# A change to a kernel

A Trainium2 kernel in raw Bass. Each change is traced through the code before it is run; then its result is given, and at the end why.

## The inputs

From the reference program:

~~~python
D_MODEL = 1024
BATCH = 1
SEQ = 512
DEPTH = 2
D_FF = 2816
MLSTM_HEADS = 4
MLSTM_HEAD_DIM = 64
MLSTM_WIDTH = MLSTM_HEADS * MLSTM_HEAD_DIM
MLSTM_CHUNK = 64
SSM_HEADS = 8
SSM_HEAD_DIM = 64
SSM_WIDTH = SSM_HEADS * SSM_HEAD_DIM
SSM_STATE = 128
SSM_GROUPS = 2
SSM_CONV = 4
SSM_CONV_DIM = SSM_WIDTH + 2 * SSM_GROUPS * SSM_STATE
SSM_CHUNK = 128
DIFF_HEADS = 4
DIFF_QK_DIM = 32
DIFF_V_DIM = 64
DIFF_WIDTH = DIFF_HEADS * DIFF_V_DIM
Q_BLOCK = 128
REL_BUCKETS = 32
REL_MAX_DIST = 128
D_MIX = MLSTM_WIDTH + SSM_WIDTH + DIFF_WIDTH
IN_SPLIT_SIZES = (MLSTM_WIDTH, MLSTM_WIDTH, MLSTM_WIDTH, MLSTM_WIDTH, MLSTM_HEADS, MLSTM_HEADS,
                  SSM_WIDTH, SSM_CONV_DIM, SSM_HEADS,
                  2 * DIFF_HEADS * DIFF_QK_DIM, 2 * DIFF_HEADS * DIFF_QK_DIM, DIFF_WIDTH)
D_IN = sum(IN_SPLIT_SIZES)
NORM_EPS = 1e-6
DEPTH_2 = 1
GRID_W = 64
CTX_LEN = 256
MIX_WIDTH = D_MODEL
DN_WIDTH = MIX_WIDTH // 2
DN_HEADS = 4
DN_HEAD_DIM = DN_WIDTH // DN_HEADS
def setup_inputs(seed=0):
    out = dict(first_inputs(seed))
    for name, value in second_inputs(seed + 1).items():
        if name != "x":
            out[name + "_2"] = value
    return out
def setup_inputs(seed=0):
    import zlib
    import numpy as np
    out = dict(_drawn_inputs(seed))
    spreads = {}
    factors = {'ssm_conv_b': 5.277,
     'ctx_2': 6.973,
     'c_ctx_2': 8.0,
     'b_mod_2': 8.0,
     'norm1_2': 8.0,
     'norm2_2': 8.0,
     'a_log_2': 3.73,
     'dn_norm_2': 8.0,
     'pool_scale_2': 4.297,
     'norm_f_2': 2.827}
    for name, (base, spread) in spreads.items():
        noise = np.random.default_rng([zlib.crc32(name.encode()), seed]).standard_normal(out[name].shape)
        drawn = base * np.exp(spread * noise) if base else spread * noise
        out[name] = __import__('jax').numpy.asarray(drawn.astype(out[name].dtype))
    for name, factor in factors.items():
        out[name] = (out[name] * factor).astype(out[name].dtype)
    return out
~~~

## The kernel

This version passes the check below. Parts that the changes do not touch are left out, as marked.

~~~python
import math
import numpy as np
import concourse.bass as bass
import concourse.mybir as mybir
from concourse.alu_op_type import AluOpType as ALU
F32 = mybir.dt.float32
FR = mybir.dt.float32r
U32 = mybir.dt.uint32
ACT = mybir.ActivationFunctionType
AX = mybir.AxisListType.X
T = 512
D = 1024
# ... lines 13 to 20 left out
SLOT = 2048
CONSTS = ["ident", "one", "b32", "GE", "GT", "LE", "LT", "NEGU", "I2"]
def const_arrays():
# ... lines 24 to 36 left out
    oh = ((bucket[None, :] == np.arange(32)[:, None]) & (rel >= 0)[None, :]).astype(np.float32)
# ... lines 38 to 51 left out
    return k, oh, neg.astype(np.float32), np.ascontiguousarray(box), np.tile(inv.reshape(1, 2048), (128, 1)).astype(np.float32)
# ... lines 53 to 55 left out
ROWS = [(f"{n}{l}", w) for l in range(2) for n, w in
# ... lines 57 to 59 left out
    out, at = {}, 0
# ... lines 61 to 67 left out
    def tick(self, key, by=1):
        self.n += by
        assert self.value.setdefault(key, self.n) == self.n, key
        return self.sem, by
    def at(self, key):
        return self.sem, (self.value.get(key, 1) if self.k.counting else self.value[key])
class Part:
    def __init__(self, count, name):
        self.count, self.name = count, name
    def tick(self, key, by=1):
        return self.count.tick((self.name, key), by)
    def at(self, key):
        return self.count.at((self.name, key))
# ... lines 81 to 83 left out
    def wait_ge(self, *points):
        for sem, v in points:
            if self.seen.get(sem.name, 0) < v:
                self.seen[sem.name] = v
                self.h.wait_ge(sem, v)
# ... lines 89 to 91 left out
class Ring:
    def __init__(self, k, name, slots, before=None):
        self.slots, self.count, self.released = slots, 0, {}
        self.landed = [k.count(f"{name}{i}") for i in range(len(slots))]
        self.before = before or {}
# ... lines 97 to 99 left out
    def place(self, n):
        return n % len(self.slots)
    def last(self, n):
        return n - len(self.slots)
    def free(self, e, n):
        i = self.place(n)
        if n >= len(self.slots):
            for c, key in self.released.get(self.last(n), ()):
                e.wait_ge(c.at(key))
        else:
            for c, key in self.before.get(i, ()):
                e.wait_ge(c.at(key))
    def load(self, e, n, src, w=SLOT):
        i = self.place(n)
        self.free(e, n)
        e.h.dma_start(self.slots[i][:, 0:w], src).then_inc(*self.landed[i].tick(n, 16))
    def at(self, n):
        return self.landed[self.place(n)].at(n)
    def slot(self, n, w=SLOT):
        return self.slots[self.place(n)][:, 0:w]
# ... lines 120 to 127 stand in the diff
    def joined(self, k, a, b):
        a, b = self.slots[a], self.slots[b]
        at = [k.where[x[0].tensor.name] + x[0].offset for x in (a, b)]
        return len(a) == len(b) == 1 and at[0] + SLOT == at[1]
    def place(self, n):
        m = n - len(self.slots)
        return n if m < 0 else self.turns[m % len(self.turns)]
    def last(self, n):
        m = n - len(self.slots)
        return self.turns[m] if m < len(self.turns) else n - len(self.turns)
    def load(self, e, n, src):
        i, c = self.place(n), 0
        self.free(e, n)
        for part in self.slots[i]:
            w = part.shape[1]
            e.h.dma_start(part, src[:, c:c + w]).then_inc(*self.landed[i].tick(n if c + w == SLOT else (n, c), 16))
            c += w
    def load_two(self, e, n, src, whole=True):
        i = self.place(n)
        if n >= len(self.slots) and i in self.wide:
            if not whole:
                for x in range(2):
                    self.free(e, n + x)
                    c = slice(x * SLOT, x * SLOT + SLOT)
                    e.h.dma_start(self.wide[i][:, c], src[:, c]).then_inc(*self.landed[self.place(n + x)].tick(n + x, 16))
                return
            self.free(e, n)
            self.free(e, n + 1)
            e.h.dma_start(self.wide[i], src).then_inc(*self.landed[i].tick(n, 16))
            self.both[n + 1] = n
        else:
            self.load(e, n, src[:, 0:SLOT])
            self.load(e, n + 1, src[:, SLOT:2 * SLOT])
# ... lines 161 to 179 stand in the diff
            if a in self.wide:
                c += 4 * (n & 1)
                return self.wide[a][:, c * 512:c * 512 + 512]
        for part in self.slots[self.place(n)]:
            if c * 512 < part.shape[1]:
                return part[:, c * 512:c * 512 + 512]
            c -= part.shape[1] // 512
def mm(e, out, l, r, start=True, stop=True):
    return e.h.matmul(out, l, r, start=start, stop=stop)
# ... lines 189 to 192 left out
def tt(e, out, a, b, op):
    return e.h.tensor_tensor(out, a, b, op)
# ... lines 195 to 198 left out
def stt(e, out, a, s, b, op0, op1):
    return e.h.scalar_tensor_tensor(out, a, s, b, op0, op1)
def act(e, out, a, f, bias=0.0, scale=1.0, acc=None):
    if acc is not None:
        return e.h.activation(out, a, f, bias=bias, scale=scale, accum_out=acc)
    return e.h.activation(out, a, f, bias=bias, scale=scale)
def v3(ap, a):
    return ap.rearrange("p (a b) -> p a b", a=a)
# ... lines 207 to 218 left out
class Kernel:
    def __init__(self, nc, A, out_x):
        self.nc, self.A, self.out_x, self.counting = nc, A, out_x, True
# ... lines 222 to 224 left out
        self.bank = [nc.alloc_psum_tensor(f"ps{i}", [128, 512], F32) for i in range(8)]
        al = self.al
        self.ring = Ring(self, "w_landed", [al(SLOT) for _ in range(NSLOT)])
# ... lines 228 to 235 left out
        self.rows = self.rowsf[:, 0:rn]
        self.MOD = v3(al(96), 48)
        self.A1, self.A2, self.Ac = al(8), al(8), al(8)
        self.ms, self.warm = al(8), al(8)
        self.sw = v3(self.fr(al(1024)), 32)
        self.swh, self.swl = self.sw[:, :, 0:16], self.sw[:, :, 16:32]
        self.xT = v3(al(4096), 8)
# ... lines 243 to 248 left out
        self.two = [al(512), al(512)]
# ... lines 250 to 260 left out
    def count(self, name):
        if name not in self.counts:
            self.counts[name] = Count(self.nc, name, self)
        return self.counts[name]
    def at(self, a, n, dt=F32):
        h = self.nc.alloc_sbuf_tensor_at(f"b{self.nbuf}", [128, n], dt, offset=MEM_AT + 4 * a)
        self.nbuf += 1
        self.where[h.name] = a
        return h[:, :]
# ... lines 270 to 276 left out
    def reset(self, to=None):
# ... lines 278 to 280 left out
    def parts(self, hi, lo, n=512):
        h, l = v3(self.fr(hi), 8), v3(self.fr(lo), 8)
        return lambda k: (h[:, k, 0:n], l[:, k, 0:n])
    def col(self, n, i=0, w=1):
        return self.cols[:, self.coff[n][0] + i:self.coff[n][0] + i + w]
    def row(self, n):
# ... lines 287 to 295 left out
        self.P, self.S, self.V, self.G = (Part(k.count(f"{kind}_{n}"), name) for n in ("sums", "acts", "vecs", "pools"))
        self.ends = []
        self.two, self.nacc, self.rstd = k.two, k.nacc, k.rstd
# ... lines 299 to 308 left out
    def __init__(self, kind, n, half, src, tag, nf=8):
        self.kind, self.n, self.half, self.src, self.tag, self.nf = kind, n, half, src, tag, nf
class Dense(Stage):
    after, presplit = None, False
# ... lines 313 to 316 left out
    def add(self, kind, src, w, tag, nf=8):
# ... lines 318 to 330 left out
    def first(self):
# ... lines 332 to 353 left out
        hi, lo, src = self.views(i)
# ... lines 355 to 362 left out
        hi, lo, src = self.views(i)
# ... lines 364 to 373 left out
    def fm_pe(self, e, i, bank, n, src, ready, order=range(8)):
# ... lines 375 to 381 left out
    def tok_pe(self, e, i, bank, src, ready, tiles=(0, 1)):
# ... lines 383 to 404 left out
    def stat_dve(self, e, k, src):
        if k == 0:
            return
        acc = self.nacc[:, 0:src.shape[1]]
# ... lines 409 to 435 left out
    def scale_act(self, e, bank, n, dst, full=None):
# ... lines 437 to 444 left out
    def scale_dve(self, e, n, src, dst, scale_col, shift_col=None, full=None, behind=()):
# ... lines 446 to 480 left out
        e.h.tensor_copy(self.small_in()[0:32, 0:n], bank[0:32, 0:n]).then_inc(*self.V.tick("small"))
# ... lines 482 to 502 left out
    def act(self, e):
        k, A, after = self.k, self.k.A, self.after
        e.h.dma_start(k.cols, A["cols"]).then_inc(*self.dma["cols"].tick(0, 16))
        for i in range(4):
            e.h.dma_start(k.xT[:, 2 * i:2 * i + 2, :], v3(A["xt"], 8)[:, 2 * i:2 * i + 2, :]).then_inc(*self.dx[i].tick(0, 16))
        e.h.dma_start(k.kst, A["k_const"]).then_inc(*self.dma["k_const"].tick(0, 16))
        e.wait_ge(self.V.at("warm"))
        act(e, k.warm[:, 2:3], k.warm[:, 0:1], ACT.Copy)
        after.split_act(e, 0)
        e.wait_ge(self.dma["cols"].at(0))
        for c in range(8):
            after.pre_act(e, c)
        after.split_act(e, 2)
        after.split_act(e, 1)
        for c in range(8):
            self.stat_act(e, c, k.xT[:, c, :], self.x_there(c))
        yield
    def dve(self, e):
        k, after = self.k, self.after
# ... lines 522 to 535 left out
        self.oh, self.rb, self.neg = al(640), al(4), al(640)
# ... lines 537 to 567 left out
        k, B = self.k, self.k.bank
# ... lines 569 to 580 left out
    def act(self, e, name, i):
        k, A = self.k, self.k.A
        if name == "small":
            e.wait_ge(self.dma["smallw"].at(0))
            e.h.copy(k.swh, v3(self.smw, 32)).then_inc(*self.S.tick("swh"))
        elif name == "silu":
            e.wait_ge(self.dma["crow"].at(0))
            act(e, self.tmp, self.crow, ACT.Tanh, scale=0.5).then_inc(*self.S.tick("tanh"))
        elif name == "MOD":
            self.consts(e)
# ... lines 591 to 645 left out
        self.raw, self.cn, self.ctmp, self.tile0, self.dst, self.scale = raw, n, tmp, tile0, dst, scale
# ... lines 647 to 707 left out
class Delta(Stage):
# ... lines 709 to 711 left out
    def __init__(self, k, name, nt, kT, Kt, Vt, qT, ab, O, groups, parts, al, host=None):
        super().__init__(k, "delta", name)
        self.ready, self.after = host is None, None
# ... lines 715 to 719 left out
        part = lambda a: [a[:, 128 * q:128 * q + 128] for q in range(m)]
# ... lines 721 to 731 left out
        self.B = k.bank[8 - m:]
        self.last = "state" if qT is None else "out"
# ... lines 734 to 737 left out
    def steps(self):
        for name in self.SETUP[4:] if self.ready else self.SETUP:
            yield name, 0
        made = False
        for r in range(len(self.rounds)):
            for n in ("ex", *self.NAMES) if r == 0 else self.NAMES:
                first = r == 0 and n == "ex" and not made
                made = made or first
# ... lines 746 to 768 left out
    def act(self, e, *step):
        return self.act_step(e, *step) if step else self.run(e, self.act_step, self.after and self.after.early_act)
# ... lines 771 to 794 left out
    def cs(self, step, j):
        return slice(self.tile(step, j) * 128, self.tile(step, j) * 128 + 128)
    def half(self, j):
        return (0, 64) if j < 4 else (64, 0)
    def pe_step(self, e, name, r):
        k, P, S, V, G, K = self.k, self.P, self.S, self.V, self.G, self.k.K
# ... lines 801 to 817 left out
        for j in J if name not in self.SETUP else ():
# ... lines 819 to 830 left out
            elif name == "kk":
                kh = self.kT[:, j % 4, self.cs(s, j)]
# ... lines 833 to 900 left out
        P, S, V = self.P, self.S, self.V
        R = (slice(0, 64), slice(64, 128))
        (L, M), (B, C) = ([x[j % self.m] for j in pair] for x in (self.LB, self.B))
        I, lo = self.AI[pair[0] % self.m // 2], 64 if lev < 4 else 128
# ... lines 905 to 922 left out
        k, P, S, V = self.k, self.P, self.S, self.V
# ... lines 924 to 985 left out
    def weights(self, e, r, j, part):
        K, s = self.k.K, self.rounds[r][0]
        if r:
            e.wait_ge(self.P.at((*self.old(r, j), "ex")))
        ts(e, self.XB[j % self.m], K["GT"] if j < 4 else K["LT"], self.sc(self.x, s, j), ALU.mult).then_inc(
            *part.tick((s, j, "XB")))
    def dve_step(self, e, name, r):
        k, P, S, V, G, K = self.k, self.P, self.S, self.V, self.G, self.k.K
# ... lines 994 to 1087 left out
        k, S, G = self.k, self.S, self.G
# ... lines 1089 to 1137 left out
        self.two, self.rstd = [al(256), al(256)], al(256)
        self.nacc = self.rstd
        self.vT = v3(al(4 * 256), 4)
# ... lines 1141 to 1164 left out
        src, dst = (self.kT, self.Kt) if m < 2 else (self.vT, self.Vt)
# ... lines 1166 to 1171 left out
        k, P, S, V, B = self.k, self.P, self.S, self.V, self.k.bank
# ... lines 1173 to 1198 left out
    def act(self, e, name, i):
        k, P, S, V, B = self.k, self.P, self.S, self.V, self.k.bank
        if name == "load":
            e.h.dma_start(self.cT, v3(k.A["ctxt"], 8)).then_inc(*self.dma.tick(0, 16))
        elif name == "stat":
            self.stat_act(e, i, self.cT[:, i, :], self.dma.at(0))
        elif name == "norm":
            self.norm_act(e, B[6], 256)
        elif name == "scale":
            e.wait_ge(V.at(("unshifted", i)))
            act(e, self.hp(i)[0], self.two[i % 2], ACT.Identity, k.MOD[:, i, 1:2]).then_inc(*S.tick(("nhi", i)))
        elif name == "item":
            self.put_act(e, i, self.bank(i), self.host.P.at(("sum", self.at_item[i])))
        elif name == "conv":
            self.conv_act(e, i)
        elif name == "root":
            self.croot_act(e, 0)
        elif name == "turn" and i % 2:
            e.wait_ge(P.at(("turn", i)))
            e.h.copy(self.turn(i)[1], B[4 + i][:, :]).then_inc(*S.tick(("turn", i)))
    def dve(self, e, name, i):
        k, P, S, V, B = self.k, self.P, self.S, self.V, self.k.bank
# ... lines 1221 to 1307 left out
    def place(self, i):
        return self.mine.index(i)
# ... lines 1310 to 1318 left out
        late = 3 if self.before.name == "start" else 1
# ... lines 1320 to 1342 left out
        k, P, S, V = self.k, self.P, self.S, self.V
# ... lines 1344 to 1373 left out
    def act(self, e):
        k, P, S, V = self.k, self.P, self.S, self.V
        self.enter(e)
        for name, i in self.steps():
            if name == "guest":
                self.guest.act(e, *i)
                yield
                continue
            tag = self.items[min(i, len(self.items) - 1)].tag
            if name == "split":
                self.split_act(e, i)
            elif name == "nsplit":
                self.after.split_act(e, i)
            elif name == "norm":
                self.norm_act(e, k.bank[7], 512)
            elif name == "read" and tag[0] == "item":
                self.guest.act(e, *tag)
            elif name == "read" and tag[0] == "up":
                f = tag[1]
                grp = self.group(f)
                t, g = k.two[f % 2], self.g[f % 2]
                e.wait_ge(V.at(("g", f)))
                if f >= 2:
                    e.wait_ge(V.at(("alo", f - 2)))
                act(e, t, g, ACT.Tanh, scale=0.5).then_inc(*S.tick(("tanh", f)))
                e.wait_ge(V.at(("both", f)))
                if grp:
                    e.wait_ge(P.at(("sum", self.index["down", grp - 1, 7])))
                e.h.copy(self.ahi[:, f - self.f0[grp], :], t).then_inc(*S.tick(("ahi", f)))
            elif name == "read" and tag[0] == "down" and tag[1] == 3:
                d = tag[2]
                if self.pre_next:
                    self.after.pre_act(e, d)
                self.stat_act(e, d, k.xT[:, d, :], V.at(tag))
            yield
    def dve(self, e):
        k, P, S, V = self.k, self.P, self.S, self.V
# ... lines 1411 to 1453 left out
class Mixer(Dense):
# ... lines 1455 to 1491 left out
        self.both = [v3(cut(2112, 260), 4), v3(cut(2624, 260), 4)]
# ... lines 1493 to 1506 left out
        for kind, name, first, n in (("fm", "xbc", 2, 4), ("fm", "qk", 0, 2), ("tok", "V1", 8, 1), ("fm", "dqk", 6, 2),
                                     ("tok", "dv", 12, 1), ("tok", "z", 10, 2), ("tok", "mo", 9, 1)):
# ... lines 1509 to 1714 left out
        k, P, S, V, G, K, B = self.k, self.P, self.S, self.V, self.G, self.k.K, self.k.bank
# ... lines 1716 to 1943 left out
        k, P, S, V, B = self.k, self.P, self.S, self.V, self.k.bank
# ... lines 1945 to 1977 left out
        P, S, V, B = self.P, self.S, self.V, self.k.bank
# ... lines 1979 to 1996 left out
        P, S, V, B = self.P, self.S, self.V, self.k.bank
# ... lines 1998 to 2018 left out
        k, P, S, V, G, B = self.k, self.P, self.S, self.V, self.G, self.k.bank
# ... lines 2020 to 2192 left out
    def dve(self, e):
        k, P, S, V, K, B, G = self.k, self.P, self.S, self.V, self.k.K, self.k.bank, self.G
        self.enter(e)
        for name, i in self.steps():
# ... lines 2197 to 2353 left out
                e.h.tensor_copy(self.St[:, 0, :], self.wide(0)).then_inc(*V.tick(("S", i, 1)))
# ... lines 2355 to 2372 left out
            elif name == "sroot":
                ms = self.sms
# ... lines 2375 to 2396 left out
    def rms_dve(self, e, i, Y, ms, which, there):
        V, S, l = self.V, self.S, self.l
        ms = v3(ms, 4)
# ... lines 2400 to 2405 left out
            e.h.tensor_reduce(ms, sq, AX, ALU.add).then_inc(*V.tick((which, "sum")))
# ... lines 2407 to 2421 left out
        k, V, G, S = self.k, self.V, self.G, self.S
# ... lines 2423 to 2480 left out
        k, S, V = self.k, self.S, self.V
# ... lines 2482 to 2489 left out
        S, V = self.S, self.V
# ... lines 2491 to 2494 left out
        k, P, S, V, B = self.k, self.P, self.S, self.V, self.k.bank
# ... lines 2496 to 2518 left out
class Mixer2(Conv):
# ... lines 2520 to 2528 left out
        self.vT = self.O = v3(vTf, 4)
# ... lines 2530 to 2633 left out
    def box_pe(self, e, g, bank, bx):
        wide = sorted(range(4), key=lambda t: self.reach(g, t).start - self.reach(g, t).stop)
        for part in (self.uhi4, self.ulo4):
            for t in wide:
                first = part is self.uhi4 and t == wide[0]
# ... lines 2639 to 2649 left out
        src, dst = (self.kT, self.Kt) if m < 4 else (self.vT, self.Vt)
        return [src[:, i, t * 128:t * 128 + 128] for i in range(4)], dst[:, t, :]
    def pe(self, e):
        k, P, S, V, B = self.k, self.P, self.S, self.V, self.k.bank
# ... lines 2654 to 2727 left out
        k, P, S, V, B = self.k, self.P, self.S, self.V, self.k.bank
# ... lines 2729 to 2775 left out
        k, P, S, V, B = self.k, self.P, self.S, self.V, self.k.bank
# ... lines 2777 to 2833 left out
class MixerOut(Dense):
# ... lines 2835 to 2837 left out
        self.ms = k.oms
        at = k.where[m.O.tensor.name]
# ... lines 2840 to 2885 left out
    def mean_dve(self, e, t):
        c = self.rooted(t)
        ms = self.ms[:, c]
# ... lines 2889 to 2892 left out
    def root_act(self, e, t):
        ms = self.ms[:, self.rooted(t)]
# ... lines 2895 to 2931 left out
    def part_pe(self, e, i, order, start, stop):
        hi, lo, _ = self.views(i)
        e.wait_ge(self.lower(i).at(("lo", i)))
        for c in order:
            e.wait_ge((self.V if c < 4 else self.G).at(("ylo", c)))
# ... lines 2937 to 2942 left out
        k, P, S, V, B = self.k, self.P, self.S, self.V, self.k.bank
# ... lines 2944 to 2971 left out
    def act(self, e):
        k, P, S, V, B = self.k, self.P, self.S, self.V, self.k.bank
        for t in (0, 3):
            self.square_act(e, t)
        for t in (0, 3):
            self.root_act(e, t)
        self.enter(e)
        e.h.dma_start(self.wr, v3(k.A["smallw"][:, 384:512], 8)).then_inc(*self.dma.tick(0, 16))
        for c in range(4):
            e.wait_ge(P.at(("turn", c)))
            e.h.copy(self.op(c)[0], B[c][:, :]).then_inc(*S.tick(("yhi", c)))
        e.wait_ge(S.at(("ssq", 15)))
        for i in range(8):
            self.stat_act(e, i, k.xT[:, i, :], V.at(("x", i)))
            if i == 7:
                act(e, k.warm[:, 3:4], k.warm[:, 0:1], ACT.Sqrt)
            act(e, self.xw[:, i, :], k.xT[:, i, :], ACT.Copy, scale=k.A2[:, i:i + 1]).then_inc(*S.tick(("xw", i)))
            if i + 3 < 8:
                self.split_act(e, i + 3)
        yield
    def dve(self, e):
        k, P, S, V, B = self.k, self.P, self.S, self.V, self.k.bank
# ... lines 2994 to 2997 left out
        for c in range(4):
            e.wait_ge(S.at(("yhi", c)))
            tt(e, self.op(c)[1], B[c][:, :], self.op(c)[0].bitcast(F32), ALU.subtract).then_inc(*V.tick(("ylo", c)))
        for i in range(8):
# ... lines 3002 to 3007 left out
            if i == 0:
# ... lines 3009 to 3013 left out
                e.h.tensor_reduce(self.wsum, self.wrs.rearrange("p a b -> p b a"), AX, ALU.add).then_inc(*V.tick("wsum"))
# ... lines 3015 to 3018 left out
class Experts(Dense):
    def __init__(self, k, m):
        super().__init__(k, "exp", "exp")
        al = k.al
        at = k.where[k.units.tensor.name]
# ... lines 3024 to 3027 left out
        self.ex = [al(512), al(512)]
        self.wk = [x[0:32, 0:256] for x in self.ex]
        self.vals, self.vT, self.ixf, self.idxf, self.iot = al(64), al(8), al(8), al(64), al(512)
# ... lines 3031 to 3035 left out
        later_a = al(2048)
# ... lines 3037 to 3042 left out
        self.hid, self.hidT = al(1024), v3(al(1024), 8)
        later_b = al(2048)
# ... lines 3045 to 3054 stand in the diff
            [tables, states[:, 512:1024]], [k.rowsf[:, 0:SLOT]], [inner], [span(k.sw, 1024), k.rstd, states[:, 0:512]]] + [
            [a] for a in (*k.ring.slots, k.b4f, worn, *half(k.hTf), yef, later_a, *half(htf), later_b, k.early)]
        self.idx, self.ixT = k.memu[:, 0:64], k.memu[:, 64:72]
        self.dma = {n: k.count(f"d_{n}") for n in ("h",)}
        self.gat = [k.count(f"gather{i}") for i in range(8)]
# ... lines 3060 to 3066 stand in the diff
        return self.k.A[w][4 * pr + 2 * half + kh]
    def load_first(self, e, n):
        x = n % 2
        self.ring.load(e, n, self.weights(n)[:, x * SLOT:x * SLOT + SLOT])
    def sp(self, e):
# ... lines 3072 to 3085 left out
            self.load_first(e, n)
        for i in range(4):
            e.wait_ge(S.at(("ht", 2 * i + 1)))
# ... lines 3089 to 3100 stand in the diff
    def wide_pe(self, e, pr, m, bank, src, halves=(0, 1)):
# ... lines 3102 to 3114 stand in the diff
            self.ring.released[n + 1] = [(P, ("w", pr, m, kh))]
    def tr_pe(self, e, name, pr, h, src):
        for c in range(4):
# ... lines 3118 to 3129 stand in the diff
            e.wait_ge(V.at(("ye", pr, 1)), V.at(("oh", pr)))
            if c >= 4:
                e.wait_ge(V.at(("y", pr, c - 4)))
            elif c >= 2:
                e.wait_ge(V.at(("xT", pr + 1, c - 2)))
            b, f = self.k.bank[4 + c % 4], slice(c * 128, c * 128 + 128)
            mm(e, b[:, :], self.yhi[:, f], self.oh[pr % 2], True, False)
# ... lines 3137 to 3143 stand in the diff
            p = mm(e, k.bank[4 + j][:, c * 128:c * 128 + 128], f.to_broadcast([128, 128]), k.K["ident"])
        p.then_inc(*self.P.tick(("row", j)))
    def xtbank(self, i):
# ... lines 3147 to 3172 stand in the diff
        for t in range(4):
            p = mm(e, B[7][:, t:t + 1], k.nacc[:, t * 128:t * 128 + 128], k.K["one"][:, 0:1])
        p.then_inc(*P.tick("norm"))
# ... lines 3176 to 3183 left out
        for src, rev, b, name in ((self.vals, self.rev[:, 64:128], 0, "vT"), (self.idxf, self.rev[:, 0:64], 2, "ixT")):
            e.wait_ge(S.at(("ht", 3)), V.at("idxf" if b else "rev"))
            for x in range(2):
                for y in range(2):
                    one = k.K["ident"][0:32, 16 * y:16 * y + 16].rearrange("p (a b) -> p b a", b=2)[:, x, :]
# ... lines 3189 to 3197 stand in the diff
                    e.wait_ge(V.at(("hid", pr - 1, m // 2)))
# ... lines 3199 to 3228 stand in the diff
    def ht_pe(self, e, m):
        i, k0, x = m // 2, 4 * (m % 2), self.before
# ... lines 3231 to 3238 left out
    def act(self, e):
# ... lines 3240 to 3242 left out
        act(e, k.ms[:, 0:4], k.ms[:, 0:4], ACT.Sqrt).then_inc(*S.tick("rstd"))
# ... lines 3244 to 3246 left out
        for m in range(8):
            i, k0 = m // 2, 4 * (m % 2)
            e.wait_ge(P.at(("ht", m)), S.at("rstd"))
            act(e, self.ht[:, i, k0 * 128:k0 * 128 + 512], self.htbank(m)[:, :], ACT.Copy, scale=k.ms[:, i:i + 1]).then_inc(
                *S.tick(("ht", m)))
        for pr in range(8):
            x = pr % 2
            for h in range(2):
                e.wait_ge(P.at(("w", pr, 2 * h, 1)))
# ... lines 3256 to 3272 stand in the diff
            if pr == 7:
                continue
            for h in range(2):
                e.wait_ge(P.at(("w", pr, 4 + h, 1)))
                if pr:
# ... lines 3278 to 3344 stand in the diff
            e.wait_ge(P.at(("y", pr - 2, 7)))
        ts(e, self.oh[pr % 2], self.iot, self.ixf[:, pr:pr + 1], ALU.is_equal).then_inc(*V.tick(("oh", pr)))
        for h in range(2):
            e.wait_ge(P.at(("xT", pr, h)))
            shift = self.k.MOD[:, 24 + 4 * h:28 + 4 * h, 0:1].to_broadcast([128, 4, 128])
            tt(e, self.xeT[:, 4 * h:4 * h + 4, :], v3(self.k.bank[6 + h][:, :], 4), shift, ALU.add).then_inc(
# ... lines 3351 to 3357 left out
    def dve(self, e):
# ... lines 3359 to 3371 left out
        e.h.tensor_reduce(mx[:, :, 0], lg, AX, ALU.max).then_inc(*V.tick("max"))
        e.wait_ge(V.at("max"))
        tt(e, lg, lg, bc, ALU.subtract).then_inc(*V.tick("shifted"))
        e.wait_ge(S.at("exp"))
        e.h.tensor_reduce(mx[:, :, 0], lg, AX, ALU.add).then_inc(*V.tick("sum"))
# ... lines 3377 to 3397 left out
        e.wait_ge(P.at("vT"))
# ... lines 3399 to 3405 left out
        tt(e, self.ixf, B[2][:, 0:8], self.far[:, 8:16], ALU.subtract).then_inc(*V.tick("apart"))
        e.wait_ge(V.at("won"), V.at("apart"))
# ... lines 3408 to 3412 left out
        ts(e, self.vT, self.best, 0.5, ALU.mult).then_inc(*V.tick("vT"))
        e.wait_ge(V.at("ixf"), self.G.at("iota"))
        self.xT_dve(e, 0)
        for pr in range(8):
# ... lines 3417 to 3419 left out
            for h in range(2):
                e.wait_ge(S.at(("tanh", pr, h)))
                t = self.ex[h]
# ... lines 3423 to 3430 stand in the diff
                self.final_dve(e)
                continue
            for h in range(2):
                cs = slice(h * 512, h * 512 + 512)
                e.wait_ge(S.at(("ye", pr, h)), V.at("vT"))
                stt(e, self.ylo[:, cs], B[4 + h][:, :], self.vT[:, pr:pr + 1], self.yhi[:, cs].bitcast(F32), ALU.mult,
                    ALU.subtract).then_inc(*V.tick(("ye", pr, h)))
        yield
    def pool(self, e):
        k, P, V, G = self.k, self.P, self.V, self.G
        self.enter(e)
        e.h.iota(self.iot, [[1, 512]], base=0, channel_multiplier=0, allow_small_or_imprecise_dtypes=True).then_inc(
# ... lines 3443 to 3445 left out
        e.wait_ge(G.at("row"))
        ts(e, self.later[0:32, :], self.later[0:32, :], 16.0, ALU.is_ge, 256.0, ALU.mult).then_inc(*G.tick("later"))
        e.wait_ge(self.dma["h"].at(3), V.at("ixT"))
        for pr in range(8):
            if pr:
                e.wait_ge(P.at(("xT", pr - 1, 1)))
# ... lines 3452 to 3457 stand in the diff
    first = FFN(k, 0, "n1_0", Modulation)
    stages = [Begin(k), first, Mixer(k, 0), FFN(k, 1, "n2_0", Context)]
# ... lines 3460 to 3520 left out
def lay_out(i):
# ... lines 3522 to 3530 left out
    two = lambda a: a.reshape(4, 2, 128, -1).transpose(0, 2, 1, 3).reshape(4, 128, -1)
# ... lines 3532 to 3544 left out
    o["wmod"] = f(i["w_mod_2"])[0].T.reshape(24, 2, 128, 1024).transpose(0, 2, 1, 3).reshape(24, 128, 2048)
    o["crow"] = np.tile(np.concatenate([f(i["c_2"])[0].reshape(-1), f(i["c_ctx_2"]).reshape(-1)])[None], (128, 1))
# ... lines 3547 to 3552 stand in the diff
    o["poolw"] = f(i["pool_w_2"])[0].transpose(1, 0, 2).reshape(128, 512)
    c8 = lambda a: a.reshape(-1, 128).T
    cols, rows = {}, {}
    for l in range(2):
# ... lines 3557 to 3564 left out
        rows[f"gb_{l}"] = np.tile(gb, 4)
        rows[f"al_{l}"] = np.tile(f(i["ssm_A_log"])[l], 4)
# ... lines 3567 to 3580 left out
    o["rows"] = np.tile(np.concatenate([rows[n] for n, _ in ROWS])[None], (128, 1))
# ... lines 3582 to 3597 left out
~~~

## The check

Each version is built for the chip and then run in the instruction-level simulator with its race detector on. The run must end, and the outputs must be finite and agree with the reference within bounds. A version can fail by a data race, a semaphore race, a deadlock, NaN or inf, wrong values, a read of memory that it has not written, or a refusal by the build. The simulator fills memory that was never written with NaN and refuses most reads of bytes that still belong to an earlier tile.

## Change 1, to the kernel above

~~~diff
--- before.py
+++ after.py
@@ -120,8 +120,7 @@
 class Once(Ring):
     def __init__(self, k, name, slots, once, pairs):
         super().__init__(k, name, slots)
-        self.both, self.apart = {}, {}
-        self.late = [k.count(f"{name}_late{i}") for i in range(2)]
+        self.both = {}
         self.wide = {a: k.at(k.where[slots[a][0].tensor.name] + slots[a][0].offset, 2 * SLOT) for a, b in pairs if self.joined(k, a, b)}
         self.turns = [i for p in pairs for i in p]
         assert sorted(self.turns + list(once)) == list(range(len(slots)))
@@ -161,19 +160,6 @@
     def at(self, n):
         n = self.both.get(n, n)
         return self.landed[self.place(n)].at(n)
-    def load_four(self, e, n, src):
-        for c in range(4):
-            if c % 2 == 0:
-                self.free(e, n + c // 2)
-            to = self.landed[self.place(n + c // 2)] if c % 2 == 0 else self.late[c // 2]
-            self.apart[n, c] = to
-            e.h.dma_start(self.half_slot(n, c), src[:, 1024 * c:1024 * c + 1024]).then_inc(*to.tick(n + c // 2, 16))
-    def half_slot(self, n, c):
-        return self.wide[self.place(n)][:, 1024 * c:1024 * c + 1024]
-    def piece_at(self, n, c):
-        if (n, c) in self.apart:
-            return self.apart[n, c].at(n + c // 2)
-        return self.at(n + c // 2)
     def chunk(self, n, c):
         if n >= len(self.slots):
             a = self.place(n & ~1)
@@ -3045,10 +3031,11 @@
         assert k.top <= k.where[m.utf.tensor.name]
         self.oh = [k.fr(x) for x in k.two]
         self.xt = [self.xe, later_a[:, 0:1024], later_b[:, 0:1024], later_b[:, 1024:2048]]
-        self.rows = [later_a[:, 1024:1536], later_a[:, 1536:2048], k.two[0], self.iot]
         half = lambda a: [a[:, 0:SLOT], a[:, SLOT:2 * SLOT]]
         span = lambda a, n, skip=0: k.at(k.where[a.tensor.name] + skip, n)
         worn = span(m.poolw, SLOT)
+        small = span(k.sw, 1024)
+        self.rows = [later_a[:, 1024:1536], later_a[:, 1536:2048], small[:, 0:512], small[:, 512:1024]]
         tables, states = span(k.kst, 1536, 256), span(k.ctxS, 1024)
         inner = span(m.O, SLOT)
         self.slots = [[a] for a in (*half(k.low), m.utf, m.rawf[:, 0:SLOT])] + [
@@ -3060,7 +3047,7 @@
         self.ring = Once(k, "e_landed", self.slots, (6, 7, 16, 17, 20, 21),
                          ((0, 1), (2, 3), (4, 5), (8, 9), (10, 11), (12, 13), (14, 15), (18, 19)))
         assert sorted(self.ring.wide) == [0, 2, 8, 10, 14, 18]
-        self.stored = [k.count(f"out_x{i}") for i in range(4)]
+        self.stored = [k.count(f"out_x{i}") for i in range(5)]
     def weights(self, n):
         pr, m, kh = n // 24, n % 24 // 4, n % 4 // 2
         w, half = [("eg", 0), ("eu", 0), ("eg", 1), ("eu", 1), ("ed", 0), ("ed", 1)][m]
@@ -3089,12 +3076,15 @@
             e.h.dma_start(k.hd.ap()[i * 128:i * 128 + 128, :], self.ht[:, i, :]).then_inc(*self.dma["h"].tick(i, 16))
         for n in (20, 6, 18, 19):
             self.load_first(e, n)
-        for n in range(len(self.slots), 190, 2):
-            self.ring.load_two(e, n, self.weights(n), n > len(self.slots))
-        self.ring.load_four(e, 190, self.weights(190))
-        for i in range(4):
+        for n in range(len(self.slots), 192, 2):
+            self.ring.load_two(e, n, self.weights(n), len(self.slots) < n < 188)
+        for i in range(3):
             e.wait_ge(self.S.at(("out", i)), self.V.at(("out", i)))
             e.h.dma_start(k.out_x[i * 128:(i + 1) * 128, :], self.out[:, i, :]).then_inc(*self.stored[i].tick(0, 16))
+        for x, made in ((0, self.S), (1, self.V)):
+            e.wait_ge(made.at(("out", 3)))
+            c = slice(x * 512, x * 512 + 512)
+            e.h.dma_start(k.out_x[384:512, c], self.out[:, 3, c]).then_inc(*self.stored[3 + x].tick(0, 16))
         for c in self.stored:
             e.wait_ge(c.at(0))
         yield
@@ -3102,13 +3092,17 @@
         P = self.P
         for kh in halves:
             n = 24 * pr + 4 * m + 2 * kh
-            for c in range(4):
-                kk = kh * 4 + c
-                e.wait_ge(self.ring.piece_at(n, c))
+            for c in range(4 if m < 5 else 8):
+                w = 512 if m < 5 else 256
+                i, at = divmod(c * 2 * w, SLOT)
+                kk, col = (kh * 4 + c, 0) if m < 5 else (c, kh * 256)
+                first, last = kk == 0, kk == 7
+                e.wait_ge(self.ring.at(n + i))
                 for x in range(2):
-                    p = mm(e, bank[64 * x:64 * x + 64, :], src[:, kk, 64 * x:64 * x + 64],
-                           self.ring.chunk(n + c // 2, 2 * (c % 2) + x), kk == 0, kk == 7)
-                if c == 1:
+                    u, v = divmod(at + x * w, 512)
+                    p = mm(e, bank[64 * x:64 * x + 64, col:col + w], src[:, kk, 64 * x:64 * x + 64],
+                           self.ring.chunk(n + i, u)[:, v:v + w], first, last)
+                if at + 2 * w == SLOT and i == 0:
                     p.then_inc(*P.tick(("front", pr, m, kh)))
             p.then_inc(*P.tick(("w", pr, m, kh)))
             self.ring.released[n] = [(P, ("front", pr, m, kh))]
@@ -3118,12 +3112,20 @@
             kk = 4 * h + c
             p = self.k.tr(e, self.k.bank[6 + h][:, c * 128:c * 128 + 128], src[:, kk * 128:kk * 128 + 128])
         p.then_inc(*self.P.tick((name, pr, h)))
-    def xT_pe(self, e, pr):
+    def xT_pe(self, e, pr, h):
         e.wait_ge(self.gat[pr].at(0))
-        for h in range(2):
-            if pr:
-                e.wait_ge((self.S if h else self.V).at(("hidT", pr - 1, h)))
-            self.tr_pe(e, "xT", pr, h, self.xe)
+        if pr:
+            e.wait_ge((self.S if h else self.V).at(("hidT", pr - 1, h)))
+        self.tr_pe(e, "xT", pr, h, self.xe)
+    def hidT_pe(self, e, pr, h):
+        e.wait_ge(self.V.at(("hid", pr, h)))
+        if pr == 7:
+            e.wait_ge(self.S.at(("xt", 1, 3)))
+        else:
+            e.wait_ge(self.V.at(("y", pr - 1, 6 + h) if pr else ("xT", 0, h)))
+        if pr == 6:
+            e.wait_ge(self.S.at(("row", 3)))
+        self.tr_pe(e, "hidT", pr, h, self.hid)
     def y_pe(self, e, pr):
         P, V = self.P, self.V
         for c in range(8):
@@ -3137,7 +3139,7 @@
             mm(e, b[:, :], self.ylo[:, f], self.oh[pr % 2], False, True).then_inc(*P.tick(("y", pr, c)))
     def row_pe(self, e, j):
         k = self.k
-        e.wait_ge(self.V.at(("y", 6, 4 + j)))
+        e.wait_ge(self.V.at(("y", 5, 4 + j)))
         for c in range(4):
             n = 4 * (j % 2) + c
             f = k.MOD[:, 40 + n, 0:1] if j < 2 else k.col("normf", n)
@@ -3147,26 +3149,33 @@
         return self.k.bank[(6, 7, 4, 5)[i]]
     def xt_pe(self, e, h):
         for i in range(4):
-            e.wait_ge(self.V.at(("y", 6, 7)), self.S.at(("xt", 0, i) if h else ("row", (2, 3, 0, 1)[i])))
+            e.wait_ge(self.V.at(("y", 6, 7)))
+            if h:
+                e.wait_ge(self.S.at(("xt", 0, i)))
             for c in range(4):
                 p = self.k.tr(e, self.xtbank(i)[:, c * 128:c * 128 + 128], self.k.xT[:, 4 * h + c, i * 128:i * 128 + 128])
             p.then_inc(*self.P.tick(("xt", h, i)))
-    def zbank(self, h, i):
-        return self.k.bank[i if h == 0 else (6, 7, 4, 5)[i]]
-    def z_pe(self, e, h):
+    def part(self, j):
+        return slice(0, 512) if j == 0 else slice(256 + 256 * j, 512 + 256 * j)
+    def zbank(self, j, i):
+        return self.k.bank[((0, 1, 2, 3), (6, 7, 0, 1), (2, 3, 5, 4))[j][i]][:, 0:256 if j else 512]
+    def z_there(self, j, i):
+        if j == 0:
+            return self.V.at(("hid", 7, i // 2))
+        V = self.V
+        return (V.at(("hidT", 7, 0)), self.S.at(("hidT", 7, 1)), V.at(("x", 0, 0)), V.at(("x", 0, 1)), V.at(("x", 0, 2)),
+                V.at(("x", 0, 3)), V.at(("t", 1)), V.at(("t", 2)))[4 * j - 4 + i]
+    def z_pe(self, e, j):
         S, V = self.S, self.V
         for y in (self.yhi, self.ylo):
             for i in range(4):
                 if y is self.yhi:
-                    e.wait_ge(S.at(("yhi", h)))
-                    e.wait_ge(V.at(("hid", 7, i // 2)) if h == 0 else (V.at(("hidT", 7, 0)), S.at(("hidT", 7, 1)), V.at(("t", 0)),
-                                                                      V.at(("t", 1)))[i])
+                    e.wait_ge(S.at(("yhi", j)), self.z_there(j, i))
                 else:
-                    e.wait_ge(V.at(("ylo", h)))
-                p = mm(e, self.zbank(h, i)[:, :], self.oh[1][:, i * 128:i * 128 + 128], y[:, h * 512:h * 512 + 512],
-                       y is self.yhi, y is self.ylo)
+                    e.wait_ge(V.at(("ylo", j)))
+                p = mm(e, self.zbank(j, i), self.oh[1][:, i * 128:i * 128 + 128], y[:, self.part(j)], y is self.yhi, y is self.ylo)
                 if y is self.ylo:
-                    p.then_inc(*self.P.tick(("z", h, i)))
+                    p.then_inc(*self.P.tick(("z", j, i)))
     def pe(self, e):
         k, P, S, V, B = self.k, self.P, self.S, self.V, self.k.bank
         self.enter(e)
@@ -3189,9 +3198,9 @@
                     lst = (rev if y else src)[0:32, 0:64]
                     p = mm(e, B[b][64 * x:64 * x + 64, 8 * y:8 * y + 8], lst, one)
             p.then_inc(*P.tick(name))
-        self.xT_pe(e, 0)
+        for h in range(2):
+            self.xT_pe(e, 0, h)
         for pr in range(8):
-            x = pr % 2
             e.wait_ge(V.at(("xT", pr, 1)))
             for m in range(4):
                 if pr:
@@ -3199,30 +3208,29 @@
                 self.wide_pe(e, pr, m, B[m], self.xeT)
                 if pr and m == 0:
                     self.y_pe(e, pr - 1)
-                if pr == 7 and m == 1:
+                if pr == 6 and m == 1:
                     for j in range(4):
                         self.row_pe(e, j)
-                if pr == 7 and m > 1:
-                    self.xt_pe(e, m - 2)
-            for h in range(2):
-                e.wait_ge(V.at(("hid", pr, h)))
-                if pr == 7:
-                    e.wait_ge(S.at(("xt", 1, h)))
-                elif pr:
-                    e.wait_ge(V.at(("y", pr - 1, 6 + h)))
-                else:
-                    e.wait_ge(V.at(("xT", 0, h)))
-                self.tr_pe(e, "hidT", pr, h, self.hid)
+                if pr == 7 and m in (1, 2):
+                    self.xt_pe(e, m - 1)
+                if m == 2:
+                    self.hidT_pe(e, pr, 0)
+            e.wait_ge(V.at(("hidT", pr, 0)))
+            self.wide_pe(e, pr, 4, B[4], self.hidT, (0,))
+            self.hidT_pe(e, pr, 1)
             if pr < 7:
-                self.xT_pe(e, pr + 1)
-            e.wait_ge(V.at(("hidT", pr, 0)), S.at(("hidT", pr, 1)))
-            if pr == 7:
-                e.wait_ge(S.at(("xt", 1, 3)))
-            self.wide_pe(e, pr, 4, B[4], self.hidT)
-            self.wide_pe(e, pr, 5, B[5], self.hidT, (0, 1) if pr < 7 else (0,))
+                self.xT_pe(e, pr + 1, 0)
+            e.wait_ge(S.at(("hidT", pr, 1)))
+            self.wide_pe(e, pr, 4, B[4], self.hidT, (1,))
+            if pr < 7:
+                self.xT_pe(e, pr + 1, 1)
+                self.wide_pe(e, pr, 5, B[5], self.hidT)
+        self.wide_pe(e, 7, 5, B[5], self.hidT, (0,))
         self.z_pe(e, 0)
-        self.wide_pe(e, 7, 5, B[5], self.hidT, (1,))
+        e.wait_ge(V.at(("t", 0)))
+        self.wide_pe(e, 7, 5, B[4], self.hidT, (1,))
         self.z_pe(e, 1)
+        self.z_pe(e, 2)
         yield
     def htbank(self, m):
         return self.k.bank[(4, 5, 6, 0, 1, 3, 4, 5)[m]]
@@ -3256,17 +3264,16 @@
                 if pr:
                     e.wait_ge(V.at(("hid", pr - 1, h)))
                 act(e, self.ex[h], B[2 * h][:, :], ACT.Tanh, scale=0.5).then_inc(*S.tick(("tanh", pr, h)))
-                if pr == 7 and h == 0:
-                    e.wait_ge(V.at(("oh", 7)))
+                if pr == 6 and h == 0:
                     for j in range(4):
                         e.wait_ge(P.at(("row", j)))
                         e.h.copy(self.rows[j], B[4 + j][:, :]).then_inc(*S.tick(("row", j)))
-            if pr == 7:
-                act(e, k.warm[:, 3:4], k.warm[:, 0:1], ACT.Sqrt)
-                for h in range(2):
+                if pr == 7:
                     for i in range(4):
                         e.wait_ge(P.at(("xt", h, i)))
                         e.h.copy(self.xt[i][:, h * 512:h * 512 + 512], self.xtbank(i)[:, :]).then_inc(*S.tick(("xt", h, i)))
+            if pr == 7:
+                act(e, k.warm[:, 3:4], k.warm[:, 0:1], ACT.Sqrt)
             e.wait_ge(P.at(("hidT", pr, 1)))
             e.h.copy(self.hidT[:, 4:8, :], v3(B[7][:, :], 4)).then_inc(*S.tick(("hidT", pr, 1)))
             e.wait_ge(V.at("vT"))
@@ -3278,67 +3285,74 @@
                     e.wait_ge(P.at(("y", pr - 1, 7)))
                 act(e, self.yhi[:, h * 512:h * 512 + 512], B[4 + h][:, :], ACT.Copy, scale=self.vT[:, pr:pr + 1]).then_inc(
                     *S.tick(("ye", pr, h)))
-        for h in range(2):
-            e.wait_ge(V.at(("t", h)), P.at(("y", 6, 7)))
-            e.h.copy(self.yhi[:, h * 512:h * 512 + 512], self.ex[h]).then_inc(*S.tick(("yhi", h)))
-            for i in range(4):
-                n = 4 * h + i
-                if n > 1:
-                    e.wait_ge(S.at(("square", n - 2)))
-                e.wait_ge(V.at(("x", h, i)))
-                act(e, self.xeT[:, 4 * (n % 2):4 * (n % 2) + 4, :], v3(self.xt[i][:, h * 512:h * 512 + 512], 4), ACT.Square, acc=self.ms[:, 2 * i + h:2 * i + h + 1]).then_inc(
-                    *S.tick(("square", n)))
-                if n == 6:
-                    self.final_root(e, 0)
+        def high(j):
+            c = self.part(j)
+            e.wait_ge(V.at(("t", j)), P.at(("y", 6, 7)))
+            e.h.copy(self.yhi[:, c], self.t(j)).then_inc(*S.tick(("yhi", j)))
+        def square(n, j, i):
+            if n > 1:
+                e.wait_ge(S.at(("square", n - 2)))
+            c = self.part(j)
+            scrap = self.xeT[:, 4 * (n % 2):4 * (n % 2) + (c.stop - c.start) // 128, :]
+            e.wait_ge(V.at(("x", j, i)))
+            act(e, scrap, v3(self.xt[i][:, c], (c.stop - c.start) // 128), ACT.Square,
+                acc=self.ms[:, 3 * i + j:3 * i + j + 1]).then_inc(*S.tick(("square", n)))
+        high(0)
+        for i in range(4):
+            square(i, 0, i)
+        high(1)
+        high(2)
+        for n in range(8):
+            square(4 + n, 1 + n // 2 % 2, 2 * (n // 4) + n % 2)
+            if n == 5:
+                self.final_root(e, 0)
         for i in range(4):
             if i == 1:
                 self.final_root(e, 1)
             o = self.out[:, i, 0:512]
-            e.wait_ge(V.at(("n", i)), S.at(("root", i // 2)))
-            act(e, o, o, ACT.Copy, scale=self.ms[:, 8 + i:9 + i]).then_inc(*S.tick(("out", i)))
+            e.wait_ge(self.G.at(("n", i)), S.at(("root", i // 2)))
+            act(e, o, o, ACT.Copy, scale=self.ms[:, 12 + i:13 + i]).then_inc(*S.tick(("out", i)))
         yield
+    def t(self, j):
+        return self.ex[0] if j == 0 else self.ex[1][:, 256 * j - 256:256 * j]
     def final_root(self, e, g):
-        m = self.ms[:, 8 + 2 * g:10 + 2 * g]
+        m = self.ms[:, 12 + 2 * g:14 + 2 * g]
         e.wait_ge(self.V.at(("recip", g)))
         act(e, m, m, ACT.Sqrt).then_inc(*self.S.tick(("root", g)))
     def final_mean(self, e, g):
         V = self.V
-        m, parts = self.ms[:, 8 + 2 * g:10 + 2 * g], v3(self.ms[:, 0:8], 4)[:, 2 * g:2 * g + 2, :]
-        e.wait_ge(self.S.at(("square", 5 + 2 * g)))
-        tt(e, m, parts[:, :, 0], parts[:, :, 1], ALU.add).then_inc(*V.tick(("sum", g)))
+        m, parts = self.ms[:, 12 + 2 * g:14 + 2 * g], v3(self.ms[:, 0:12], 4)[:, 2 * g:2 * g + 2, :]
+        e.wait_ge(self.S.at(("square", 7 + 4 * g)))
+        e.h.tensor_reduce(m, parts, AX, ALU.add).then_inc(*V.tick(("sum", g)))
         e.wait_ge(V.at(("sum", g)))
         ts(e, m, m, 1.0 / D, ALU.mult, EPS, ALU.add).then_inc(*V.tick(("mean", g)))
         e.wait_ge(V.at(("mean", g)))
         e.h.reciprocal(m, m).then_inc(*V.tick(("recip", g)))
     def final_dve(self, e):
         P, S, V, B = self.P, self.S, self.V, self.k.bank
-        for h in range(2):
-            cs, t = slice(h * 512, h * 512 + 512), self.ex[h]
-            if h:
-                self.final_weigh(e, 0)
-            e.wait_ge(P.at(("w", 7, 4 + h, 1)), V.at(("hid", 7, h)), S.at(("row", h)))
-            stt(e, t, B[4 + h][:, :], self.vT[:, 7:8], self.rows[h], ALU.mult, ALU.mult).then_inc(*V.tick(("t", h)))
-            if h:
-                self.final_weigh(e, 1)
-            e.wait_ge(S.at(("yhi", h)))
-            tt(e, self.ylo[:, cs], t, self.yhi[:, cs].bitcast(F32), ALU.subtract).then_inc(*V.tick(("ylo", h)))
-            if h:
-                self.final_weigh(e, 2)
-                self.final_weigh(e, 3)
-            for i in range(4):
-                x = self.xt[i][:, cs]
-                e.wait_ge(P.at(("z", h, i)), S.at(("xt", h, i)))
-                tt(e, x, x, self.zbank(h, i)[:, :], ALU.add).then_inc(*V.tick(("x", h, i)))
+        for j in range(3):
+            c, h = self.part(j), min(j, 1)
+            e.wait_ge(P.at(("w", 7, 4 + h, (1, 0, 1)[j])), V.at(("hid", 7, h)), S.at(("row", h)))
+            stt(e, self.t(j), B[(4, 5, 4)[j]][:, c.start - 512 * h:c.stop - 512 * h], self.vT[:, 7:8],
+                self.rows[h][:, c.start - 512 * h:c.stop - 512 * h], ALU.mult, ALU.mult).then_inc(*V.tick(("t", j)))
+            e.wait_ge(S.at(("yhi", j)))
+            tt(e, self.ylo[:, c], self.t(j), self.yhi[:, c].bitcast(F32), ALU.subtract).then_inc(*V.tick(("ylo", j)))
+            for i in range(4) if j == 0 else ():
+                self.final_x(e, 0, i)
+        for g in range(2):
+            for n in range(4):
+                self.final_x(e, 1 + n // 2, 2 * g + n % 2)
         self.final_mean(e, 0)
         for i in range(4):
-            e.wait_ge(S.at(("root", i // 2)), S.at(("row", 3)))
-            stt(e, self.out[:, i, 512:1024], self.xt[i][:, 512:1024], self.ms[:, 8 + i:9 + i], self.rows[3], ALU.mult,
+            e.wait_ge(S.at(("root", i // 2)), S.at(("row", 3)), P.at(("w", 7, 3, 0)))
+            stt(e, self.out[:, i, 512:1024], self.xt[i][:, 512:1024], self.ms[:, 12 + i:13 + i], self.rows[3], ALU.mult,
                 ALU.mult).then_inc(*V.tick(("out", i)))
             if i == 0:
                 self.final_mean(e, 1)
-    def final_weigh(self, e, i):
-        e.wait_ge(self.V.at(("x", 0, i)), self.S.at(("row", 2)), self.P.at(("w", 7, 3, 0)))
-        tt(e, self.out[:, i, 0:512], self.xt[i][:, 0:512], self.rows[2], ALU.mult).then_inc(*self.V.tick(("n", i)))
+    def final_x(self, e, j, i):
+        x = self.xt[i][:, self.part(j)]
+        e.wait_ge(self.P.at(("z", j, i)), self.S.at(("xt", min(j, 1), i)))
+        tt(e, x, x, self.zbank(j, i), ALU.add).then_inc(*self.V.tick(("x", j, i)))
     def xT_dve(self, e, pr):
         P, V = self.P, self.V
         if pr >= 2:
@@ -3423,8 +3437,9 @@
                 stt(e, t, t, 1.0, B[2 * h][:, :], ALU.add, ALU.mult).then_inc(*V.tick(("silu", pr, h)))
                 e.wait_ge(V.at(("silu", pr, h)), P.at(("w", pr, 2 * h + 1, 1)))
                 tt(e, self.hid[:, h * 512:h * 512 + 512], t, B[2 * h + 1][:, :], ALU.mult).then_inc(*V.tick(("hid", pr, h)))
-            e.wait_ge(P.at(("hidT", pr, 0)))
-            e.h.tensor_copy(self.hidT[:, 0:4, :], v3(B[6][:, :], 4)).then_inc(*V.tick(("hidT", pr, 0)))
+                if h == 0:
+                    e.wait_ge(P.at(("hidT", pr, 0)))
+                    e.h.tensor_copy(self.hidT[:, 0:4, :], v3(B[6][:, :], 4)).then_inc(*V.tick(("hidT", pr, 0)))
             if pr < 7:
                 self.xT_dve(e, pr + 1)
             if pr == 7:
@@ -3452,6 +3467,10 @@
             e.h.indirect_dma_start(self.xe, None, k.hd.ap(),
                                    bass.IndirectOffsetOnAxis(ap=self.ixT[:, pr:pr + 1], axis=0)).then_inc(
                 *self.gat[pr].tick(0, 16))
+        e.wait_ge(P.at(("w", 7, 3, 0)), self.S.at(("row", 2)))
+        for i in range(4):
+            e.wait_ge(V.at(("x", 0, i)))
+            tt(e, self.out[:, i, 0:512], self.xt[i][:, 0:512], self.rows[2], ALU.mult).then_inc(*G.tick(("n", i)))
         yield
 def build(nc, A, out_x):
     k = Kernel(nc, A, out_x)
@@ -3547,6 +3566,9 @@
     for n, k in (("eg", "w_gate_2"), ("eu", "w_up_2"), ("ed", "w_down_2")):
         w = f(i[k])[0]
         o[n] = w.reshape(8, 2, 2, 4, 128, 2, 512).transpose(0, 5, 2, 4, 3, 1, 6).reshape(32, 128, 4096)
+        if n == "ed":
+            quarters = w.reshape(8, 2, 8, 128, 4, 256)[:, :, :, :, 2:4].transpose(0, 4, 3, 2, 1, 5)
+            o[n].reshape(8, 2, 2, 128, 4096)[:, 1] = quarters.reshape(8, 2, 128, 4096)
     k8 = lambda a: a.reshape(8, 128, -1).transpose(1, 0, 2).reshape(128, -1)
     sm = [np.concatenate([w_[:, 1024:1032], w_[:, 2568:2576]], 1) for w_ in f(i["w_in"])]
     o["smallw"] = np.concatenate([k8(sm[0]), k8(sm[1]), k8(w2[:, 1536:1552]), k8(f(i["w_router_2"])[0])], 1)
~~~

### Trace

1. Hunks in order.
- `Once` drops `late`, `apart`, `load_four`, `half_slot` and `piece_at`.
- `rows[2]` and `rows[3]` move from `k.two[0]` and `iot` into `k.sw`.
- `stored` grows to five semaphores.
- The last loads (188, 190) become `load_two` with `whole` false, and the store of token tile 3 is halved.
- `wide_pe` for m=5 computes 256-column halves over all eight kk.
- `xT_pe` and `hidT_pe` go by half, and rows are made at pair 6.
- The final `z` goes in three parts over banks 0-7.
- ACT, DVE and Pool tails are rearranged: `ms` now uses columns 0-15, and Pool does `("n", i)`.
- The DVE copy of `hidT` half 0 moves between the two `hid` products.
- `lay_out` repacks half of `ed`.

2. Weight layout. `quarters` reshapes to (pr, x, kk, p, q, 256), takes q 2:4, and is transposed to (pr, q, p, kk, x, 256). Column = kk·512 + x·256, row block = q. `o[n].reshape(8, 2, 2, 128, 4096)[:, 1]` selects half 1, then kh; a reshape after a transpose made a fresh array, so the assignment reaches it. In `wide_pe`, m=5, c=0 gives i=0, at=0, with (u,v) = (0,0) and (0,256). At c=3, at=1536, and u=3. At c=7, i=1, at=1536. The addresses agree, and the output lands at `col` = kh·256, which is model column 512+256·kh.

3. Do m<5 addresses survive? w=512: c=1 gives at=1024, u=2 and 3; c=2 gives i=1, u=0. This is the old `2 * (c % 2) + x`. The "front" tick falls at c=1 for m<5 (1024+1024=2048) and at c=3 for m=5 (1536+512), the last read of slot n in both.

4. Does the second start in one bank spoil the first half? For m=5, kh=1 starts in bank 5 after kh=0 has run kk 0..7 with stop. The Trainium skill says a first matmul clears bits and not data, so the finished 256 columns stay. x=0 and x=1 are in different quadrants. For m=4, the split halves keep one group in bank 4, and only banks 6 and 7 are written between.

5. Ring. There are 22 slots and 16 turns. n=188: 166 mod 16 = 6, turn 8, a wide slot; 190 goes to turn 10. With `whole` false, each half waits `free(n + x)`: 188 on released[172], `front(7,1,0)`, and 189 on `w(7,1,0)`. It ticks its own `landed`, and `both` gets no entry, so `ring.at(189)` uses landed[9]. Loads 182-191 use turns 0-5 and 8-11. PE still consumes n in rising order, so no load waits on a later read.

6. `rows[2:4]` in `k.sw`. This is part of slot 7, `[span(k.sw, 1024), k.rstd, ...]`, which is in the once list. Load 7 is consumed at pair 0, m=1. ACT writes the rows at pair 6 after `P.at(("row", j))`, which is later on PE; the matmuls complete in order. The old `V.at(("oh", 7))` wait guarded `iot` and is no longer needed, since `iot` and `two[0]` are not overwritten.

7. Rows at pair 6, banks 4-7. `row_pe` waits `V y(5, 4 + j)`. The next writer of these banks is `hidT_pe(6, 0)`, with `S.at(("row", 3))`; bank 4's wide product follows it. ACT's copy after tanh(6,0) needs only PE's m=1 work, which does not wait for tanh(6,1). The lines of DVE that issue y are left out (3417-3419), before the tanh loop.

8. Could DVE's early `P.at(("hidT", pr, 0))` lock? PE reaches it after m=2, needing `V hid(pr-1,1)` and `V hid(pr,0)`, both earlier on DVE. At pair 7 it also needs `S xt(1,3)`. ACT does tanh(7,0), the xt(0,i) copies, tanh(7,1) after w(7,2,1), then the xt(1,i) copies; `xt_pe(0)` is after m=1 and `xt_pe(1)` after m=2, just before the wait. The order is open. The overwritten `hidT[:, 0:4]` was last read by pair pr-1's m=5, earlier on PE than the transpose.

9. `xT_pe(pr + 1, 0)` writes bank 6 after `V hidT(pr,0)`, half 1 writes bank 7 after `S hidT(pr,1)`. Pool's gather waits `("xT", pr - 1, 1)`, still the last read of `xe`. Bank 4 before `wide_pe(4, (0,))` is covered by `V y(pr-1,6)`, beyond y 4 and 5; at pair 7 by `S xt(1,3)`.

10. `xt_pe(0)` has lost its row waits. Are banks 6, 7, 4, 5 free? `V y(6,7)` is the last reader, and the row copies were closed at pair 6. It also completes every addition to `k.xT`.

11. Final banks. t(0) reads bank 4; PE waits `V.at(("t", 0))` before `wide_pe(7, 5, B[4], ..., (1,))` writes columns 256:512. t(1) reads bank 5, 0:256 after w(7,5,0); t(2) bank 4, 256:512 after w(7,5,1), matching `c.start - 512 * h`. `z_pe(1)` uses banks 6, 7, 0, 1 behind hidT(7,0), S hidT(7,1), x(0,0), x(0,1). `z_pe(2)` uses 2, 3, 5, 4 behind x(0,2), x(0,3), t(1), t(2). Each index 4j-4+i names the previous reader of that bank.

12. Lock in the tail? DVE: t0, ylo0, x(0,·), t1, ylo1, t2, ylo2, x(1..2,·). ACT: high0, squares 0-3, high1, high2, squares 4-11. PE: w(7,5,0), z0, w(7,5,1), z1, z2. z0 needs yhi0 and ylo0 only; high2 needs t2, which needs yhi1, issued before it. DVE's x additions wait only on P and finished copies. All advance.

13. Means. Square 4+n for n=0..3 is (1,0),(1,1),(2,0),(2,1); so square 7 completes tokens 0 and 1, and 11 tokens 2 and 3. `final_root(0)` comes after square 9 and needs `recip(0)`, which needs square 7. DVE then does out(0) and mean(1), needing square 11, which ACT issues before its own out(0). The reduce goes [128,2,3] to [128,2]. Columns reach 15; the allocation of `self.ms` is left out, though 8-11 were already in use.

14. Pool's new multiply has only SBUF operands: `out`, `xt`, `rows[2]`. It waits `w(7,3,0)`, `S row 2` and `V x(0,i)`. Loads 180 and 181 are turns 14 and 15, slots 18 and 19, which no later load refills; where `out` lies is left out, and the wait is the one used before. ACT then scales in place after `G n(i)`. DVE's read of `xt` columns 512:1024 follows root, hence the squares, hence both additions.

15. Stores: tiles 0-2 wait both engines, tile 3's halves wait S and V separately on disjoint columns, and all five counts are waited.

16. Weighing: no fault is found. The riskiest new access is the reuse of bank 4 for the last down half, closed by `e.wait_ge(V.at(("t", 0)))`; the unseen width of `self.ms` is the remaining doubt. The forecast is that the version passes.

Verdict before the run: it passes the check (chance of passing: 83 in 100).

### Result

The version passed the check. It also gave the right result on a Trainium2 chip.

## Why change 1 passed

A near version failed with a data race:

~~~text
PsumBankConflict: PSUM bank conflict (core 0): DVE READ(ps5) and the earlier PE WRITE(ps5) both use PSUM bank 5, partitions 0-31, and nothing orders them: the earlier instruction is PE instruction #13750 and engine DVE is only synchronized with PE instructions through #13743.
Prior Instruction I-27583 :  PE Matmult out=[dt.float32@ps5_set+256:[[512, 64], [1, 256]]] in=[dt.float32@b383_433_set+1536:[[4096, 128], [1, 256]], dt.float32@b370_420_set+384:[[1024, 128], [1, 64]]] start_tensor_calc=False stop_tensor_calc=False tile_size=(128, 64) tile_position=(0, 0) 
[cut]
~~~

From that version to this one:

~~~diff
--- before.py
+++ after.py
@@ -3159,10 +3159,11 @@
         return slice(0, 512) if j == 0 else slice(256 + 256 * j, 512 + 256 * j)
     def zbank(self, j, i):
-        c = self.part(j)
-        return self.k.bank[i if j == 0 else (6, 7, 4, 0)[i]][:, c.start - 512 * (j > 0):c.stop - 512 * (j > 0)]
+        return self.k.bank[((0, 1, 2, 3), (6, 7, 0, 1), (2, 3, 5, 4))[j][i]][:, 0:256 if j else 512]
     def z_there(self, j, i):
         if j == 0:
             return self.V.at(("hid", 7, i // 2))
-        return (self.V.at(("hidT", 7, 0)), self.S.at(("hidT", 7, 1)), self.V.at(("t", 0)), self.V.at(("x", 0, 0)))[i]
+        V = self.V
+        return (V.at(("hidT", 7, 0)), self.S.at(("hidT", 7, 1)), V.at(("x", 0, 0)), V.at(("x", 0, 1)), V.at(("x", 0, 2)),
+                V.at(("x", 0, 3)), V.at(("t", 1)), V.at(("t", 2)))[4 * j - 4 + i]
     def z_pe(self, e, j):
         S, V = self.S, self.V
@@ -3227,5 +3228,6 @@
         self.wide_pe(e, 7, 5, B[5], self.hidT, (0,))
         self.z_pe(e, 0)
-        self.wide_pe(e, 7, 5, B[5], self.hidT, (1,))
+        e.wait_ge(V.at(("t", 0)))
+        self.wide_pe(e, 7, 5, B[4], self.hidT, (1,))
         self.z_pe(e, 1)
         self.z_pe(e, 2)
@@ -3332,5 +3334,5 @@
             c, h = self.part(j), min(j, 1)
             e.wait_ge(P.at(("w", 7, 4 + h, (1, 0, 1)[j])), V.at(("hid", 7, h)), S.at(("row", h)))
-            stt(e, self.t(j), B[4 + h][:, c.start - 512 * h:c.stop - 512 * h], self.vT[:, 7:8],
+            stt(e, self.t(j), B[(4, 5, 4)[j]][:, c.start - 512 * h:c.stop - 512 * h], self.vT[:, 7:8],
                 self.rows[h][:, c.start - 512 * h:c.stop - 512 * h], ALU.mult, ALU.mult).then_inc(*V.tick(("t", j)))
             e.wait_ge(S.at(("yhi", j)))
~~~

The place most open to breaking is the last down half. `wide_pe(7, 5, ..., (1,))` writes 256 columns while the vector engine may be reading the first half for `t(1)`.

In the near version both halves went into `B[5]`. The message shows a PE write at `ps5_set+256`, 256 columns wide, with input offsets +1536 and +384. These are c=3, kk=3, x=0 of the second half. DVE was synchronized through #13743. Seven matmuls later, #13750 is that product, if #13743 is the last z(0,3) product that `final_x(0, 3)` waits on. The DVE instruction is not printed; likely it is the `stt` for `t(1)`, which reads columns 0:256 of bank 5 after `("w", 7, 5, 0)`. The columns are disjoint, yet the Trainium skill's PSUM page states that two engines in one bank and quadrant collide at any address, and the message applies the same rule.

Here the half goes to `B[4]`, behind `e.wait_ge(V.at(("t", 0)))`, after the last earlier read of that bank. Of `t(0)` to `t(2)`, only `t(1)` reads bank 5, and `t(2)` reads `B[(4, 5, 4)[j]]` after `("w", 7, 5, 1)`. `z_pe(2)` then enters banks 5 and 4 behind `V.at(("t", 1))` and `V.at(("t", 2))`.

The trace in hindsight. The forecast was right. Step 11 decided it: it lists the wait on `t(0)`, the banks of `t(0)` to `t(2)`, and the previous reader of each `z` bank. It did not say that keeping the half in bank 5 would collide with `t(1)`.

Step 4: "For m=5, kh=1 starts in bank 5" holds for pairs 0 to 6; at pair 7 it starts in bank 4.
Step 12: "z0 needs yhi0 and ylo0 only" is false; `z_there` also makes it wait on `V.at(("hid", 7, i // 2))`, which was ticked earlier.
Step 5: the numbers that it calls turns (8, 10, 0-5 and 8-11) are slots, the values of `self.turns`; loads 182 to 191 are turns 0 to 9, as step 14 counts them.

Steps 7 and 8 rested on left-out lines for where the vector engine does y, and steps 13 and 14 for the width of `ms` and the place of `out`. The pass shows that these do not break the check.

To carry over. When a last matmul product is split so that another engine reads the first half early, check that the second half writes a different PSUM bank or quadrant, or waits for that read; disjoint columns of one bank and quadrant do not suffice.
